# A change to a kernel

A Trainium2 kernel in raw Bass. Each change is traced through the code before it is run; then its result is given, and at the end why.

## The inputs

From the reference program:

~~~python
D_MODEL = 1024
BATCH = 1
SEQ = 512
DEPTH = 1
DEC_BATCH = 1
DEC_SEQ = 256
PAST_LEN = 128
D_MIX = D_MODEL
D_ATT = D_MIX // 2
D_CONV = D_MIX - D_ATT
ATT_HEAD_DIM = 64
N_ATT_HEADS = D_ATT // (2 * ATT_HEAD_DIM)
N_MAPS = 2 * N_ATT_HEADS
V_HEAD_DIM = 2 * ATT_HEAD_DIM
CONV_WIDTH = 3
D_IN = 3 * D_ATT + 3 * D_CONV
Q_BLOCK = 128
NUM_BUCKETS = 32
MAX_DISTANCE = 128
N_GROUPS = 4
EXPERTS_PER_GROUP = 4
N_EXPERTS = N_GROUPS * EXPERTS_PER_GROUP
TOP_K_IN_GROUP = 2
D_EXPERT = 256
PLE_DIM = 256
EPS = 1e-6
kernel_name = "hymba_diffattn_shortconv_hmoe_encoder"
_drawn_inputs = setup_inputs
def setup_inputs(seed: int = 0) -> dict:
    key = jax.random.key(seed)
    ks = jax.random.split(key, 26)
    f32 = jnp.float32
    nrm = lambda k, shape, s: jax.random.normal(k, shape, f32) * s
    gain = lambda k, shape: 1.0 + 0.02 * jax.random.normal(k, shape, f32)
    return {
        "x_prompt": nrm(ks[0], (BATCH, SEQ, D_MODEL), 1.0),
        "x_sample": nrm(ks[1], (DEC_BATCH, DEC_SEQ, D_MODEL), 1.0),
        "p_prompt": nrm(ks[2], (DEPTH, BATCH, SEQ, PLE_DIM), 1.0),
        "p_sample": nrm(ks[3], (DEPTH, DEC_BATCH, DEC_SEQ, PLE_DIM), 1.0),
        "norm_mix": gain(ks[4], (DEPTH, D_MODEL)),
        "w_in": nrm(ks[5], (DEPTH, D_MODEL, D_IN), D_MODEL ** -0.5),
        "q_norm": gain(ks[6], (DEPTH, ATT_HEAD_DIM)),
        "k_norm": gain(ks[7], (DEPTH, ATT_HEAD_DIM)),
        "lambda_q1": nrm(ks[8], (DEPTH, ATT_HEAD_DIM), 0.1),
        "lambda_k1": nrm(ks[9], (DEPTH, ATT_HEAD_DIM), 0.1),
        "lambda_q2": nrm(ks[10], (DEPTH, ATT_HEAD_DIM), 0.1),
        "lambda_k2": nrm(ks[11], (DEPTH, ATT_HEAD_DIM), 0.1),
        "attn_sub_norm": gain(ks[12], (DEPTH, V_HEAD_DIM)),
        "conv_w": nrm(ks[13], (DEPTH, CONV_WIDTH, D_CONV), CONV_WIDTH ** -0.5),
        "w_out": nrm(ks[14], (DEPTH, D_MIX, D_MODEL), D_MIX ** -0.5),
        "rel_bias": nrm(ks[15], (NUM_BUCKETS, N_MAPS), 0.1),
        "norm_ffn": gain(ks[16], (DEPTH, D_MODEL)),
        "w_group": nrm(ks[17], (DEPTH, D_MODEL, N_GROUPS), D_MODEL ** -0.5),
        "b_group": nrm(ks[18], (DEPTH, N_GROUPS), 0.01),
        "w_erouter": nrm(ks[19], (DEPTH, D_MODEL, N_EXPERTS), D_MODEL ** -0.5),
        "b_erouter": nrm(ks[20], (DEPTH, N_EXPERTS), 0.01),
        "w_gate_up": nrm(ks[21], (DEPTH, N_EXPERTS, D_MODEL, 2 * D_EXPERT), D_MODEL ** -0.5),
        "w_down": nrm(ks[22], (DEPTH, N_EXPERTS, D_EXPERT, D_MODEL), D_EXPERT ** -0.5),
        "w_ple_proj": nrm(ks[23], (DEPTH, PLE_DIM, D_MODEL), PLE_DIM ** -0.5),
        "w_ple_gate": nrm(ks[24], (DEPTH, D_MODEL, D_MODEL), D_MODEL ** -0.5),
        "ple_norm": gain(ks[25], (DEPTH, D_MODEL)),
    }
def setup_inputs(seed=0):
    import zlib
    import numpy as np
    out = dict(_drawn_inputs(seed))
    spreads = {}
    factors = {'q_norm': 3.594,
     'k_norm': 2.901,
     'lambda_k1': 8.0,
     'lambda_q2': 8.0,
     'attn_sub_norm': 4.706,
     'norm_ffn': 2.847,
     'b_group': 6.245,
     'b_erouter': 5.25,
     'ple_norm': 7.369}
    for name, (base, spread) in spreads.items():
        noise = np.random.default_rng([zlib.crc32(name.encode()), seed]).standard_normal(out[name].shape)
        drawn = base * np.exp(spread * noise) if base else spread * noise
        out[name] = __import__('jax').numpy.asarray(drawn.astype(out[name].dtype))
    for name, factor in factors.items():
        out[name] = (out[name] * factor).astype(out[name].dtype)
    return out
~~~

## The kernel

This version passes the check below. Parts that the changes do not touch are left out, as marked.

~~~python
from contextlib import ExitStack
import numpy as np
import concourse.bass as bass
from concourse import mybir
F32 = mybir.dt.float32
F32R = mybir.dt.float32r
F16 = mybir.dt.float16
I32 = mybir.dt.int32
U32 = mybir.dt.uint32
ALU = mybir.AluOpType
ACT = mybir.ActivationFunctionType
AX_X = mybir.AxisListType.X
P = 128
D = 1024
KD = D // P
SEQS = (512, 256)
TOK = sum(SEQS)
TILES = TOK // P
PROMPT_TILES = SEQS[0] // P
D_ATT = 512
HEADS = 4
MAPS = 2 * HEADS
HD = 64
VD = 128
# ... lines 25 to 33 left out
N = 512
# ... lines 35 to 42 left out
MOE_ORDER = list(range(E))
CONV_B, X_B, GATE_B, Q_B, K_B, V_B = range(6)
# ... lines 45 to 48 left out
WS = 8
RS = 6
GW = 896
REL = 1024
# ... lines 53 to 79 left out
def build(nc, x, xT, pT, w_in, w_out, w_ple, w_moe, w_gate, w_route, gains, cols, rows, rel_bias,
          consts, counts, hot, late, zeros, y_prompt, y_sample):
    bias_dram = nc.dram_tensor("bias_table", (MAPS, REL), F32, kind="Internal").ap()
# ... lines 83 to 86 left out
    with ctx:
# ... lines 88 to 94 left out
        def sb(name, shape, dt, region, off=0):
            return nc.alloc_sbuf_tensor_at(name, shape, dt, offset=at[region] + off)
# ... lines 97 to 102 left out
        W = sb("w_split", [P, WS, 2, 2, N], F32R, "W")
        RAW = sb("w_raw", [P, RS, 2, N], F32, "RAW")
        hTp = sb("h_T_prompt", [P, 2, KD, SEQS[0]], F32R, "A")
        hTs = sb("h_T_sample", [P, 2, KD, SEQS[1]], F32R, "A", 32768)
        xTr = [sb(f"x_T{j}", [P, 2, TOK], F32, r, o_) for j, (r, o_) in enumerate(
            (("R2", 0), ("R2", 6144), ("R4", 0), ("R4", 6144)))]
        xrow = [sb(f"x_row{i}", [P, D], F32, r, o_) for i, (r, o_) in enumerate(
# ... lines 110 to 122 stand in the diff
        toep = [sb("toep0", [P, 2, GW], F32, "X")] + [
            sb(f"toep{h}", [P, 2, GW], F32, "A", 7168 * (h - 1)) for h in range(1, HEADS)]
        mixA = [[sb(f"mix_att{i}_{j}", [P, HEADS, P], F32R, "A", 32768 + 4096 * i + 2048 * j)
                 for j in range(2)] for i in range(2)]
        conv_hi = [sb(f"mix_conv_hi{i}", [P, 4, P], F32R, "A", 40960 + 2048 * i) for i in range(2)]
        conv_lo = [sb(f"mix_conv_lo{i}", [P, 4, P], F32R, "R3", 4096 * i + 2048) for i in range(TILES)]
        ojunk = sb("o_junk", [P, VD], F32, "A", 31744)
        gain2 = sb("gain_ffn", [P, D], F32, "A", 45056)
        aT = [sb(f"a_T{i}", [P, N], F32, "A", 21504 + 2048 * i) for i in range(2)]
        o_tok = [sb(f"o_tok{i}", [P, N], F32, "A", 25600 + 2048 * i) for i in range(3)]
        s_sb = [[sb(f"s{i}_{m}", [P, N], F32, "TMP", 4096 * i + 2048 * m) for m in range(2)]
                for i in range(2)]
        xr = sb("x_again", [P, D], F32, "RAW")
        x2Ts = [sb("x2_T", [P, KD, P], F32, "RAW", 4096)] * (TILES - 1) + [
# ... lines 137 to 143 left out
        p_hots, q_hots = (sb(n, [P, 6, P], F16, "R1", 1536 * i)
                          for i, n in enumerate(("pair_rank_hot", "over_rank_hot")))
# ... lines 146 to 153 left out
        room = [sb(f"w_raw_room{i}", [P, 2, N], F32, "R3", 4096 * i) for i in range(6)]
# ... lines 155 to 158 left out
        xT_first = [sb(f"moe_xT_first{i}", [P, KD, P], F32R, "R3", 16384 + 4096 * i) for i in range(2)]
# ... lines 160 to 162 left out
        actT = [sb(f"moe_actT{i}", [P, 2, P], F32R, "R1", 1024 * i) for i in range(2)]
# ... lines 164 to 223 left out
        colv = sm("colv", 32)
# ... lines 225 to 233 left out
        x_rstd, x_veps = sm("x_rstd", TILES), sm("x_veps", TILES)
# ... lines 235 to 245 left out
        bank = [ctx.enter_context(nc.psum_tensor(f"bank{i}", [P, N], F32)) for i in range(8)]
# ... lines 247 to 259 left out
        a_xq, g_xr = sem("act_x_square"), sem("pool_x_rstd")
        pe_t = sem("pe_transposed")
        t_free = [sem(f"t_bank_free{i}") for i in range(4)]
        pe_acc = sem("pe_projected")
        acc_free = [sem(f"acc_bank_free{i}") for i in range(3)]
# ... lines 265 to 268 left out
        pe_b, a_b, b_st = sem("pe_bias"), sem("act_bias"), sem("bias_stored")
# ... lines 270 to 274 left out
        d_on, pe_ot, a_mix, d_mix, a_mixc, d_mixc = (sem(n) for n in (
# ... lines 276 to 313 left out
        ident = cst[:, C_ID:C_ID + P]
        def tk(i):
            return slice(i * P, (i + 1) * P)
        def f(t):
            return t.bitcast(F32)
        def slot_free(eng, u):
# ... lines 320 to 322 left out
            if v0 < OUT0:
# ... lines 324 to 326 left out
                else:
                    eng.wait_ge(pe_acc, TILES * (b + 1))
# ... lines 329 to 363 left out
        def moe_raw(unit):
# ... lines 365 to 367 left out
            if t % 3 == 1:
                src, loaded, first = raw(MOE0 + j)
# ... lines 370 to 373 left out
        def moe_hi(unit, sets=None):
            src, loaded, n = moe_raw(unit)
# ... lines 376 to 380 left out
            nc.scalar.activation(W[:, WSLOT[unit], 0], src, ACT.Copy).then_inc(hi_done, 1)
# ... lines 382 to 388 left out
        def split_hi(u):
            src, loaded, n = raw(u)
            nc.scalar.wait_ge(loaded, 16 * n)
            nc.scalar.activation(W[:, u % WS, 0], src, ACT.Copy).then_inc(hi_done, 1)
        def split_lo(u):
            nc.vector.wait_ge(hi_done, u + 1)
            nc.vector.tensor_tensor(W[:, u % WS, 1], raw(u)[0], f(W[:, u % WS, 0]),
                                    ALU.subtract).then_inc(lo_done, 1)
        def three(out, hi, lo, whi, wlo, first, last):
            nc.tensor.matmul(out, hi, whi, start=first, stop=False)
            nc.tensor.matmul(out, lo, whi, start=False, stop=False)
            return nc.tensor.matmul(out, hi, wlo, start=False, stop=last)
        def parts(i):
# ... lines 402 to 408 stand in the diff
            (h, i) for i in range(2, TILES) for h in range(HEADS)]
        NI = len(ITEMS)
        VP = PROMPT_TILES
# ... lines 412 to 427 left out
        def _(sp):
            def unit(src, u):
                dst, loaded, _ = raw(u)
                if u >= RS:
                    sp.wait_ge(lo_done, u - RS + 1)
                sp.dma_start(dst, src).then_inc(loaded, 16)
            def x_row(i):
                if i >= 3:
                    sp.wait_ge(a_xq, i - 2)
                elif i == 2:
                    sp.wait_ge(a_xh, 4)
                sp.dma_start(xrow[i % 3][:], x[tk(i)]).then_inc(xrow_ld[i % 3], 16)
            def toeplitz(h):
                src = bass.AP(bias_dram.tensor, 2 * h * REL + 1,
                              [[1, P], [REL, 2], [1, GW]])
                sp.dma_start(toep[h][:], src).then_inc(toep_ld[h], 16)
# ... lines 444 to 452 left out
            for u in range(4, PLE0):
# ... lines 454 to 457 left out
                if u == 8:
                    sp.wait_ge(a_b, 2)
                    sp.dma_start(bias_dram, bias_sb[:]).then_inc(b_st, 16)
                if u == 20:
                    sp.dma_start(cl[:], late).then_inc(late_ld, 16)
                    for j in range(2):
                        sp.dma_start(y_dram[j * TOK:j * TOK + P], zeros).then_inc(late_ld, 16)
                    sp.wait_ge(b_st, 16)
                    sp.wait_ge(a_xq, TILES)
                    toeplitz(0)
            sp.wait_ge(pe_acc, TILES * V_B + VP)
            for h in range(1, HEADS):
                toeplitz(h)
            sp.wait_ge(pe_acc, 36)
            sp.dma_start(gain2[:], gains[1]).then_inc(gain2_ld, 16)
            def x_again(i):
# ... lines 474 to 477 left out
                sp.dma_start(xr[:], x[tk(i)]).then_inc(xr_ld, 16)
            def store_h2(i):
                if i < TILES - 1:
                    sp.wait_ge(d_h2, 2 * i + 2)
                    sp.dma_start(h2_dram[tk(i)], h2[i % 2][:]).then_inc(h_st[i % 2], 16)
                    return
                for half in range(2):
                    c = slice(half * N, (half + 1) * N)
                    sp.wait_ge(a_x2, TILES + 2 + half)
                    sp.dma_start(h2_dram[tk(i), c], h2_last[:, c]).then_inc(h_st[i % 2], 16)
# ... lines 488 to 492 left out
            def store_x2(i):
                sp.dma_start(x2_dram[tk(i)], x2[i][:]).then_inc(x2_st, 16)
            def moe_unit(unit):
                t, j = unit
                dst, loaded, _ = moe_raw(unit)
                if t > LAST:
                    src = w_gate[j]
                else:
                    src = w_moe[MOE_ORDER[t - 1], j]
# ... lines 502 to 504 left out
                sp.dma_start(dst, src).then_inc(loaded, 16)
# ... lines 506 to 537 left out
            def set_unit(src, j):
                sp.dma_start(RAW[:, (MOE0 + j) % RS], src[j]).then_inc(lp_ld[j], 16)
            n = sp.value_load(trips[0:1, 0:1], min_val=1, max_val=OVER_TILES + 1)
            src = expert(0)
# ... lines 542 to 549 left out
            with sp.Fori(0, n) as i:
                src = expert(i + 1)
# ... lines 552 to 554 left out
                src = expert(i)
# ... lines 556 to 573 left out
            def x2_again(i):
                sp.wait_ge(lo_done, MOE0 + AT[(LAST - 1 if i < 4 else LAST), i] + 1)
                sp.dma_start(x2[i][:], x2_dram[tk(i)]).then_inc(room_ld[i], 16)
# ... lines 577 to 606 left out
            for i in range(TILES):
# ... lines 608 to 613 left out
                dst = y_prompt[tk(i)] if i < PROMPT_TILES else y_sample[tk(i - PROMPT_TILES)]
# ... lines 615 to 620 left out
        def _(pool):
# ... lines 622 to 624 left out
            def inv_root(ss, n, e):
                steps[0] += 1
                pool.tensor_scalar(ss, ss, e, None, ALU.add).then_inc(g_sum, 1)
                pool.wait_ge(g_sum, steps[0])
                return pool.tensor_tensor(ss, ss, mhalf[:, 0:n], ALU.pow)
            pool.wait_ge(a_xq, TILES)
            pool.tensor_scalar(x_veps[:], x_rstd[:], EPS, EPS, ALU.add, ALU.mult).then_inc(g_xr, 1)
            inv_root(x_rstd[:], TILES, EPS).then_inc(g_xr, 1)
# ... lines 633 to 653 left out
            pool.tensor_scalar(x2_part[:], x2_part[:], EPS, None, ALU.add).then_inc(g_sum, 1)
            pool.wait_ge(g_sum, steps[0] - 1)
            pool.wait_ge(a_x2, TILES + 1)
            last = x2_ssq[:, TILES - 1:TILES]
            pool.tensor_tensor(last, last, x2_part[:], ALU.add).then_inc(g_sum, 1)
            pool.wait_ge(g_sum, steps[0])
            pool.tensor_tensor(last, last, mhalf[:, 0:1], ALU.pow).then_inc(g_x2, 1)
            def fetch(buf, rows_, loaded):
                pool.indirect_dma_start(buf[:], None, h2_dram,
                                        bass.IndirectOffsetOnAxis(ap=rows_, axis=0),
                                        bounds_check=TOK - 1, oob_is_err=False).then_inc(loaded, 16)
# ... lines 665 to 725 left out
        def _(act):
            act.dma_start(colv[:, 0:15 + 2 * KD], cols).then_inc(gain_ld, 16)
            def x_hi(k):
# ... lines 729 to 732 left out
                act.activation(hTp[:, 0, k], xTr[k // 2][:, k % 2, 0:SEQS[0]], ACT.Copy,
                               scale=colv[:, 23 + k:24 + k]).then_inc(a_xh, 1)
            def x_hi_sample(k):
                act.activation(hTs[:, 0, k], xTr[k // 2][:, k % 2, SEQS[0]:TOK], ACT.Copy,
                               scale=colv[:, 23 + k:24 + k]).then_inc(a_xh, 1)
            def x_square(i):
                act.wait_ge(xrow_ld[i % 3], 16 * (i // 3 + 1 + (i % 3 > 0)))
                act.activation(xrow[i % 3][:], xrow[i % 3][:], ACT.Square, scale=D ** -0.5,
                               accum_out=x_rstd[:, i:i + 1]).then_inc(a_xq, 1)
# ... lines 742 to 748 left out
            act.activation(W[:, 0, 0, 0], RAW[:, 0, 0], ACT.Copy).then_inc(a_xh, 1)
# ... lines 750 to 752 left out
            act.activation(W[:, 0, 0, 1], RAW[:, 0, 1], ACT.Copy).then_inc(hi_done, 1)
# ... lines 754 to 774 left out
            act.wait_ge(g_xr, 2)
            def exps(w):
                nk = keys(ITEMS[w][1])[1]
                for m in range(2):
                    act.wait_ge(d_s, 2 * w + m + 1)
                    s = s_sb[w % 2][m][:, 0:nk]
                    act.activation(s, s, ACT.Exp, bias=mn[:, 2 * w + m:2 * w + m + 1], scale=-1.0,
                                   accum_out=Z[:, 2 * w + m:2 * w + m + 1]).then_inc(a_e, 1)
# ... lines 783 to 787 left out
            def v_out(i):
                n = TILES * V_B + i
                act.wait_ge(pe_acc, n + 1)
                act.activation(v[:, i], bank[n % 3][:], ACT.Copy,
                               scale=x_rstd[:, i:i + 1]).then_inc(acc_free[n % 3], 1)
            for b in range(6):
                for i in range(TILES if b < V_B else VP):
# ... lines 795 to 813 stand in the diff
                        if r >= 1:
                            act.wait_ge(d_ss, r)
                        act.activation(sq_tmp[:], bank[n % 3][:], ACT.Square).then_inc(a_sq, 1)
# ... lines 817 to 827 stand in the diff
                    next_unit(b, i)
                if b == CONV_B:
                    for half in range(2):
                        act.wait_ge(pe_b, half + 1)
                        act.activation(bias_sb[:, half * N:(half + 1) * N], bank[6 + half][0:MAPS],
                                       ACT.Copy, scale=-1.0).then_inc(a_b, 1)
                    act.wait_ge(dch, 4)
                    act.activation(lam[:, 0:2], lam[:, 0:2], ACT.Exp).then_inc(a_lam, 1)
            def evac_aT(w):
# ... lines 837 to 840 left out
                act.activation(aT[w % 2][:, 0:nk], bank[7][:, 0:nk], ACT.Copy).then_inc(a_at, 1)
            def o_out(w):
                h, i = ITEMS[w]
                o_, z = bank[0][:, 0:VD], rz[:, 2 * w:2 * w + 1]
# ... lines 845 to 848 left out
                act.activation(o_tok[i % 3][:, h * VD:(h + 1) * VD], o_, ACT.Copy, scale=z).then_inc(a_o, 1)
                if w >= 1:
                    act.wait_ge(a_o, 2 * w)
                act.activation(ojunk[:], o_, ACT.Square, scale=z,
                               accum_out=o_ssq[:, c:c + 1]).then_inc(a_o, 1)
            def mix_hi(i):
# ... lines 855 to 857 left out
                act.activation(mixA[i % 2][0][:], bank[7][:].rearrange("p (k t) -> p k t", k=4),
                               ACT.Copy, scale=gs[:]).then_inc(a_mix, 1)
# ... lines 860 to 866 stand in the diff
                if i == 0:
                    act.wait_ge(lo_done, PLE0)
                elif i >= 2:
                    act.wait_ge(h_st[i % 2], 16 * (i // 2))
                act.activation(h2[i % 2][:], x2[i][:], ACT.Square, scale=D ** -0.5,
                               accum_out=ss).then_inc(a_x2, 1)
            def x2T_out(i, half, b=7):
                act.wait_ge(pe_h2, 2 * i + half + 1)
                if i == 0:
                    act.wait_ge(lo_done, PLE0)
                elif half == 0:
# ... lines 878 to 884 stand in the diff
                for half in range(2):
                    if w - 1 - half in H2_AT:
# ... lines 887 to 890 left out
                    slot_free(act, LATE_UNITS[w])
                    split_hi(LATE_UNITS[w])
# ... lines 893 to 898 stand in the diff
                    split_conv_hi(0)
                if w in SPLIT_AT:
# ... lines 901 to 903 left out
            def first_hi(j):
# ... lines 905 to 907 left out
                act.activation(W[:, WSLOT[1, j], 0], first_raw[j][:], ACT.Copy).then_inc(lp_hi, 1)
            def last_stats(half):
                c = slice(half * N, (half + 1) * N)
# ... lines 911 to 922 left out
            act.activation(pTs[0][:], p_raw[:], ACT.Copy).then_inc(a_p, 1)
# ... lines 924 to 931 left out
            for half in range(2):
                c = slice(half * N, (half + 1) * N)
                act.wait_ge(d_h2, 2 * (TILES - 1) + half + 1)
                act.activation(h2_last[:, c], h2_last[:, c], ACT.Copy,
                               scale=x2_ssq[:, TILES - 1:TILES]).then_inc(a_x2, 1)
            def ple_out(i):
                for half in range(2):
                    act.wait_ge(pe_ple, 2 * i + half + 1)
                    act.activation(ple[i][:, half * N:(half + 1) * N], bank[PLE_BANK[i][half]][:],
                                   ACT.Copy).then_inc(a_ple, 1)
# ... lines 942 to 970 left out
            def y_out(t):
# ... lines 972 to 975 left out
                for half in range(2):
                    act.wait_ge(pe_y, 2 * t - 1 + half)
                    act.activation(yb[t % 2][:, half], bank[4 + half][:], ACT.Copy).then_inc(a_y, 1)
            def loop_hi(i, j):
                act.wait_ge(lp_ld[j], i * 16 + 16)
                act.activation(W[:, WSLOT[1, j], 0], RAW[:, (MOE0 + j) % RS], ACT.Copy).then_inc(lp_hi, 1)
# ... lines 982 to 990 left out
            with act.Fori(0, n) as i:
# ... lines 992 to 997 left out
                act.activation(act32[:], bank[3][:, 0:DE].rearrange("p (k t) -> p k t", k=2),
                               ACT.Copy).then_inc(lp_aat, 1)
                loop_hi(i, 3)
                act.wait_ge(lp_free, i + 1)
                for half in range(2):
                    act.wait_ge(lp_y, i * 2 + (half + 1))
                    act.activation(yb[0][:, half], bank[4 + half][:], ACT.Copy).then_inc(lp_ay, 1)
# ... lines 1005 to 1015 left out
            act.activation(act_first[:], bank[3][:, 0:DE].rearrange("p (k t) -> p k t", k=2),
                           ACT.Copy).then_inc(a_aT2, 1)
# ... lines 1018 to 1044 left out
            def x3T_hi(i, halves=(0, 1)):
                for half in halves:
                    act.wait_ge(pe_x3, 2 * i + half + 1)
                    act.activation(x3T[i % 2][0][:, 4 * half:4 * half + 4], bank[6 + half][:].rearrange(
                        "p (k t) -> p k t", k=4), ACT.Copy).then_inc(a_x3, 1)
            act.wait_ge(pe_late, 1)
            act.activation(late_hotT[:], bank[7][:, 0:2 * P].rearrange("p (e t) -> p e t", e=2),
                           ACT.Copy).then_inc(a_late, 1)
# ... lines 1053 to 1068 left out
            for i in range(TILES):
                if i + 1 < TILES:
                    x3T_hi(i + 1)
                for q, (b, c0, c1) in enumerate(PIECES[i]):
                    act.wait_ge(pe_g, 2 * i + q + 1)
                    if i >= 1:
                        act.wait_ge(d_out, 2 * (i - 1) + c0 // N + 1)
                    act.activation(sig[:, c0:c1], bank[b][:, 0:c1 - c0], ACT.Sigmoid).then_inc(a_g2, 1)
        @block.vector
        def _(dve):
            steps = [0]
            def link(ins):
                steps[0] += 1
                ins.then_inc(dch, 1)
                dve.wait_ge(dch, steps[0])
# ... lines 1084 to 1114 left out
            for j in range(2):
                ins = dve.tensor_tensor_reduce(lamv[:, 2 * j * HD:(2 * j + 1) * HD],
                                               lamv[:, 2 * j * HD:(2 * j + 1) * HD],
                                               lamv[:, (2 * j + 1) * HD:(2 * j + 2) * HD], 1.0, 0.0,
                                               ALU.mult, ALU.add, lam[:, j:j + 1])
                link(ins)
            link(dve.tensor_scalar(gs[:], colv[:, 2:3], (1.0 - LAMBDA_INIT) * VD ** 0.5, None, ALU.mult))
            link(dve.tensor_tensor(wr[:], wr[:], colv[:, 15:15 + KD].unsqueeze(2).broadcast_to(
# ... lines 1123 to 1134 stand in the diff
                if b == Q_B:
                    ins = dve.tensor_scalar(qT[i][:], tbank(m), colv[:, 0:1], -HD ** -0.5,
                                            ALU.mult, ALU.mult)
                else:
                    ins = dve.tensor_scalar(kT[:, :, tk(i)], tbank(m), colv[:, 1:2], None, ALU.mult)
                ins.then_inc(t_free[m % 4], 1)
            def scores(w):
                h, i = ITEMS[w]
                nk = keys(i)[1]
                qt = i if i < PROMPT_TILES else i - PROMPT_TILES
# ... lines 1145 to 1149 left out
                for m in range(2):
                    dve.wait_ge(pe_s, 2 * w + m + 1)
                    dve.tensor_tensor_reduce(s_sb[w % 2][m][:, 0:nk],
                                             bank[3 + 2 * (w % 2) + m][:, 0:nk],
                                             toep[h][:, m, c0:c0 + nk], 1.0, 3.0e38,
                                             ALU.add, ALU.min,
                                             mn[:, 2 * w + m:2 * w + m + 1]).then_inc(d_s, 1)
            def combine(w):
# ... lines 1158 to 1162 left out
                                              op0=ALU.mult, op1=ALU.mult))
                s0, s1 = (s_sb[w % 2][m][:, 0:nk] for m in range(2))
                dve.scalar_tensor_tensor(out=s0, in0=s1, scalar=ratio[:, w:w + 1], in1=s0,
# ... lines 1166 to 1188 stand in the diff
                        dve.reduce_sum(ss, sq_tmp[:].rearrange("p (m d) -> p m d", m=MAPS),
                                       AX_X).then_inc(d_ss, 1)
                        if i >= 1:
                            qk_out(b, i - 1)
                        dve.wait_ge(a_sd, r + 1)
# ... lines 1194 to 1207 stand in the diff
                        scores(0)
                    elif b == V_B and i == 3:
# ... lines 1210 to 1231 stand in the diff
                    link(dve.tensor_scalar(lam[:, 2:3], lam[:, 2:3], LAMBDA_INIT, None, ALU.subtract))
            def o_norm(i):
                ot = o_tok[i % 3][:].rearrange("p (h d) -> p h d", h=HEADS)
                rs = o_ssq[:, HEADS * i:HEADS * (i + 1)]
                dve.wait_ge(g_os, i + 1)
                dve.tensor_tensor(ot, ot, rs.unsqueeze(2).broadcast_to([P, HEADS, VD]),
# ... lines 1238 to 1244 left out
            def x2_sum(i, half):
# ... lines 1246 to 1248 left out
                dve.tensor_tensor(x2[i][:, c], bank[1 + half][:], xr[:, c], ALU.add).then_inc(d_x2, 1)
# ... lines 1250 to 1277 left out
            def tile_hots(i):
# ... lines 1279 to 1292 left out
                dve.tensor_tensor(t_rank_hot[:], bc(cl[:, L_IOTA:L_IOTA + P].unsqueeze(1), [2, P]),
                                  bc(t_md[:].unsqueeze(2), [2, P]), ALU.is_equal).then_inc(d_hot, 1)
# ... lines 1295 to 1300 left out
            def top(i, part):
# ... lines 1302 to 1317 left out
                else:
                    best(r_O[:, 1, i], r_lem[:], r_m2[:, i:i + 1])
                    dve.tensor_tensor(r_M[:, i], r_O[:, 0, i], r_O[:, 1, i], ALU.add).then_inc(d_m, 1)
# ... lines 1321 to 1392 left out
            dve.tensor_tensor(p_hots[:], bc(cl[:, L_IOTA:L_IOTA + P].unsqueeze(1), [6, P]),
                              bc(p_rk[:].unsqueeze(2), [6, P]), ALU.is_equal).then_inc(d_hot, 1)
# ... lines 1395 to 1403 left out
            dve.tensor_tensor(src_u[:, main], val_f[:, main], sec_f[:, main], ALU.add).then_inc(d_tab, 1)
# ... lines 1405 to 1476 left out
            dve.tensor_tensor(src_u[:, over], val_f[:, over], sec_f[:, over], ALU.add).then_inc(d_tab, 1)
# ... lines 1478 to 1534 left out
            def x3_first(half):
# ... lines 1536 to 1538 left out
                h_ = slice(half * N, (half + 1) * N)
                link(dve.scalar_tensor_tensor(out=ga[1][:, h_], in0=ga[1][:, h_], scalar=wgt[:, 0:1],
                                              in1=x2[0][:, h_], op0=ALU.mult, op1=ALU.add))
                dve.scalar_tensor_tensor(out=ga[1][:, h_], in0=gb[1][:, h_],
                                         scalar=wgt[:, TILES:TILES + 1], in1=ga[1][:, h_],
                                         op0=ALU.mult, op1=ALU.add).then_inc(d_x3, 1)
            def x3(q):
# ... lines 1546 to 1548 left out
                for half in range(2):
                    h_ = slice(half * N, (half + 1) * N)
# ... lines 1551 to 1583 left out
            for i in range(TILES):
# ... lines 1585 to 1590 left out
                for q, (_, c0, c1) in enumerate(PIECES[i]):
                    c = slice(c0, c1)
                    dve.wait_ge(a_g2, 2 * i + q + 1)
                    if i >= 1:
                        dve.wait_ge(o_st[c0 // N], 16 * i)
# ... lines 1596 to 1598 left out
                    dve.tensor_tensor(outb[:, c], outb[:, c], x2[i][:, c],
                                      ALU.add).then_inc(d_out, 1)
# ... lines 1601 to 1605 left out
        def _(pe):
            def turn(out, src, k, inc, first=0):
                for q in range(k):
                    ins = pe.transpose(out[:, q * P:(q + 1) * P], src[:, (first + q) * P:(first + q + 1) * P],
                                       ident)
                ins.then_inc(inc, 1)
            def turn_back(out, src, inc):
                for q in range(4):
                    ins = pe.matmul(out[:, q * P:(q + 1) * P], src[:, q * P:(q + 1) * P],
                                    cst[:, C_J:C_J + P], start=True, stop=True)
                ins.then_inc(inc, 1)
# ... lines 1617 to 1624 stand in the diff
                k0, nk = keys(i)
                if w >= 2:
                    pe.wait_ge(d_s, 2 * (w - 1))
                for c in range(0, nk, 256):
                    for m in range(2):
                        r = slice(m * HD, (m + 1) * HD)
# ... lines 1631 to 1651 left out
            def out_part(i, half, ks, hi, lo):
                for k in ks:
# ... lines 1654 to 1661 left out
                    elif i == TILES - 1 and k % 2:
                        ins.then_inc(w_used, 1)
            def conv_part(i, half, ks=range(4)):
# ... lines 1665 to 1667 left out
                out_part(i, half, ks, conv_hi[i % 2], conv_lo[i])
            def att_part(i, half, ks=range(4, KD)):
                pe.wait_ge(d_mix, i + 1)
                out_part(i, half, ks, *mixA[i % 2])
            pe.wait_ge(dch, 2)
            for _ in range(10):
# ... lines 1674 to 1684 stand in the diff
                        if i == k == 0:
                            continue
                        if i == 0:
                            pe.wait_ge(d_xl, 2 * k + 2)
                            if k > 0:
# ... lines 1690 to 1699 stand in the diff
                        ins.then_inc(w_used, 1)
            pe.wait_ge(c_ld, 16 * 7)
            for half in range(2):
                pe.matmul(bank[6 + half][0:MAPS], relb[0:BUCKETS, :], hot_sb[:, half * N:(half + 1) * N],
                          start=True, stop=True).then_inc(pe_b, 1)
            def project(b, i, ks):
                n = TILES * b + i
                if ks[0] == 0 and n >= 3:
                    pe.wait_ge(acc_free[n % 3], n // 3)
                h_, q = parts(i)
                for k in ks:
                    u = 4 * b + k // 2
# ... lines 1712 to 1719 stand in the diff
                        ins.then_inc(w_used, 1)
            for b in range(1, 6):
# ... lines 1722 to 1731 stand in the diff
                            turn_back(out, src, pe_t)
                        else:
                            turn(out, src, 4, pe_t)
                    if b == V_B and i % 2:
                        if i == 1:
                            for m in range(TJ[Q_B] + 2, TJ[K_B] + TILES):
                                t_ready(pe, m)
# ... lines 1739 to 1771 left out
            for n in range(TILES * V_B + 1, TILES * V_B + VP):
                pe.wait_ge(acc_free[n % 3], n // 3 + 1)
            for w in range(1, NI + 1):
                if w == 5:
                    for n in range(34, 36):
                        pe.wait_ge(acc_free[n % 3], n // 3 + 1)
# ... lines 1778 to 1889 left out
            def raw_down(half, a, done):
# ... lines 1891 to 1893 left out
                ins.then_inc(done, 1)
# ... lines 1895 to 2006 left out
def kernel(**inputs):
# ... lines 2008 to 2017 left out
    conv = a["conv_w"][0].reshape(3, 4, P).transpose(2, 0, 1).reshape(P, 12)
    cst, hot, late = constants()
    data = {
        "x": x,
        "xT": x.T.reshape(4, 2, P, TOK).transpose(0, 2, 1, 3),
        "pT": p.T.reshape(2, P, TOK).transpose(1, 0, 2),
        "w_in": units(w_in),
        "w_out": units(np.roll(a["w_out"][0], D_ATT, axis=0)),
# ... lines 2026 to 2059 left out
~~~

## The check

Each version is built for the chip and then run in the instruction-level simulator with its race detector on. The run must end, and the outputs must be finite and agree with the reference within bounds. A version can fail by a data race, a semaphore race, a deadlock, NaN or inf, wrong values, a read of memory that it has not written, or a refusal by the build. The simulator fills memory that was never written with NaN and refuses most reads of bytes that still belong to an earlier tile. The race detector takes semaphore waits and drains, with what follows from them, as order. Queue order serves between TensorE's matmuls and transposes, except in the row-tile case below; on another engine it does not order a compute instruction's write after an earlier compute instruction's read, whatever the distance. It also counts as data races, when nothing orders them, two engines on one PSUM bank and 32-partition quadrant, reads included; two matmuls from different row tiles of one tiling mode into one bank and quadrant; and two Pool instructions in which different Q7 cores both read or both write the same 16 partitions, the cores being counted from each operand's start partition. A wait on an engine's compute instruction covers its earlier compute instructions. Most reads of SBUF or PSUM bytes last written under another tensor's name are refused, padding included.

## Change 1, to the kernel above

~~~diff
--- before.py
+++ after.py
@@ -110,13 +110,18 @@
             (("X", 3072), ("R3", 8192), ("TMP", 0)))]
         tok_tmp = [sb(f"tok_tmp{i}", [P, N], F32, "TMP", 2048 * i) for i in range(2)]
         sq_tmp = sb("sq_tmp", [P, N], F32, "TMP", 4096)
-        u_tok = sb("u_tok", [P, TILES, N], F32, "R1")
+        cT = sb("c_T", [P, 4, TOK], F32, "R1")
         uT = sb("u_T", [P, 4, TOK], F32, "R2")
         convT = sb("conv_T", [P, 4, TOK], F32, "R1")
         kT = sb("k_T", [P, HEADS, TOK], F32, "R2")
         v = sb("v_tok", [P, TILES, N], F32, "R1")
         qT = [sb(f"q_T{i}", [P, HEADS, P], F32, "R3", 4096 * i) for i in range(TILES)]
-        gc = [sb(f"conv_out{i}", [P, 4, P], F32, "R3", 4096 * i + 2048) for i in range(TILES)]
+        gcs = sb("conv_out", [P, TILES, 2, 4, P], F32, "R3")
+        gc = [gcs[:, i, 1] for i in range(TILES)]
+        rs = [sb("row_scale_prompt", [P, SEQS[0]], F32, "R4"),
+              sb("row_scale_sample", [P, SEQS[1]], F32, "R4", 4096)]
+        rs2 = [sb("row_scale2_prompt", [P, SEQS[0]], F32, "R4", 8192),
+               sb("row_scale2_sample", [P, SEQS[1]], F32, "R4", 5120)]
         x2 = [sb(f"x2_{i}", [P, D], F32, "R3", 4096 * i) for i in range(TILES)]
         hot_sb = sb("hot_sb", [BUCKETS, REL], F32, "R3")
         bias_sb = sb("bias_sb", [MAPS, REL], F32, "R3", 4096)
@@ -402,7 +407,23 @@
             return (hTp, i) if i < PROMPT_TILES else (hTs, i - PROMPT_TILES)
         def t_ready(eng, m):
             eng.wait_ge(t_free[m % 4], m // 4 + 1)
-        TJ = {X_B: 0, GATE_B: 6, Q_B: 12, K_B: 18}
+        TJ = {Q_B: 0, K_B: 6}
+        def span(i):
+            return ((slice(i, i + 1), slice(0, SEQS[0]), 0) if i < 4 else
+                    (slice(2 * i - 8, 2 * i - 6), slice(SEQS[0], TOK), 1))
+        def across(out, i, k, w, first, last):
+            for c in range(*span(i)[0].indices(4)):
+                if i < 4:
+                    o_, xh, xl = out[:], hTp[:, 0, k], hTp[:, 1, k]
+                else:
+                    o_, xh, xl = (out[:, (c % 2) * SEQS[1]:(c % 2 + 1) * SEQS[1]], hTs[:, 0, k],
+                                  hTs[:, 1, k])
+                once = i < 4 or c % 2 == 0
+                done = i < 4 or c % 2 == 1
+                nc.tensor.matmul(o_, w[:, 0, k % 2, tk(c)], xh, start=first and once, stop=False)
+                nc.tensor.matmul(o_, w[:, 0, k % 2, tk(c)], xl, start=False, stop=False)
+                ins = nc.tensor.matmul(o_, w[:, 1, k % 2, tk(c)], xh, start=False, stop=last and done)
+            return ins
         def keys(i):
             return (0, SEQS[0]) if i < PROMPT_TILES else (SEQS[0], SEQS[1])
         ITEMS = [(0, 0), (0, 1), (1, 0), (2, 0), (3, 0), (1, 1), (2, 1), (3, 1)] + [
@@ -795,19 +816,14 @@
                     n = TILES * b + i
                     if b == CONV_B:
                         act.wait_ge(pe_acc, n + 1)
-                        act.activation(u_tok[:, i], bank[n][:], ACT.Copy,
-                                       scale=x_rstd[:, i:i + 1]).then_inc(acc_free[n % 3], 1)
-                    elif b == X_B:
-                        m = TJ[b] + i
-                        act.wait_ge(pe_t, m + 1)
-                        act.activation(uT[:, :, tk(i)], bank[3 + m % 4][:].rearrange(
-                            "p (k t) -> p k t", k=4), ACT.Copy).then_inc(t_free[m % 4], 1)
-                    elif b == GATE_B:
-                        act.wait_ge(pe_acc, n + 1)
-                        if i >= 2:
-                            act.wait_ge(pe_t, TJ[b] + i - 1)
-                        act.activation(tok_tmp[i % 2][:], bank[n % 3][:], ACT.Copy,
-                                       scale=x_rstd[:, i:i + 1]).then_inc(acc_free[n % 3], 1)
+                        cs, ts, sample = span(i)
+                        act.activation(cT[:, cs, ts], bank[n][:].rearrange("p (c t) -> p c t", c=1 + sample),
+                                       ACT.Copy).then_inc(acc_free[n % 3], 1)
+                    elif b == X_B and i == 1:
+                        act.wait_ge(pe_b, 3)
+                        for func, dst in ((ACT.Square, rs2), (ACT.Copy, rs)):
+                            for q in range(2):
+                                act.activation(dst[q][:], bank[3 + q][:, 0:SEQS[q]], func).then_inc(a_b, 1)
                     elif b in (Q_B, K_B):
                         r = n - TILES * Q_B
                         act.wait_ge(pe_acc, n + 1)
@@ -817,11 +833,11 @@
                         act.wait_ge(d_ss, r + 1)
                         act.activation(qk_ss[:, 8 * r:8 * r + 8], qk_ss[:, 8 * r:8 * r + 8], ACT.Sqrt,
                                        bias=x_veps[:, i:i + 1], scale=1.0 / HD).then_inc(a_sd, 1)
-                    else:
+                    elif b == V_B:
                         if i == 0:
                             table(ACT.Exp, 1)
-                            for m in range(TJ[GATE_B] + 2, TJ[GATE_B] + TILES):
-                                t_ready(act, m)
+                            for j in range(3):
+                                act.wait_ge(acc_free[j], 2 * GATE_B + 2)
                         v_out(i)
                         if i == 2:
                             exps(0)
@@ -860,7 +876,7 @@
             def split_conv_hi(i):
                 if i >= 2:
                     act.wait_ge(pe_wo, 2 * (i - 2) + 2)
-                act.activation(conv_hi[i % 2][:], gc[i][:], ACT.Copy).then_inc(a_mixc, 1)
+                act.activation(conv_hi[i % 2][:], gc[i], ACT.Copy).then_inc(a_mixc, 1)
             def x2_stats(i):
                 ss = x2_ssq[:, i:i + 1]
                 act.wait_ge(d_x2, 2 * i + 2)
@@ -878,7 +894,6 @@
                     act.wait_ge(pe_r, i)
                 act.activation(x2Ts[i][:, 4 * half:4 * half + 4], bank[b][:].rearrange(
                     "p (k t) -> p k t", k=4), ACT.Copy).then_inc(a_h2, 1)
-            exps(1)
             for w in range(1, NI + 1):
                 if w - 1 in O_AT:
                     mix_hi(O_AT[w - 1])
@@ -893,6 +908,8 @@
                 if 2 <= w < NI:
                     exps(w)
                 evac_aT(w - 1)
+                if w == 1:
+                    exps(1)
                 if w == 4:
                     v_out(4)
                     v_out(5)
@@ -1123,12 +1140,44 @@
                 [P, KD, ROUTES]), ALU.mult))
             def tbank(m):
                 return bank[3 + m % 4][:].rearrange("p (k t) -> p k t", k=4)
-            def gate_mul(i):
-                m = TJ[GATE_B] + i
-                dve.wait_ge(pe_t, m + 1)
+            def conv(i, n):
+                cs, ts, sample = span(i)
+                c_ = cT[:, cs, ts]
+                wide = [1 + sample, SEQS[sample]]
+                if i == 0:
+                    dve.wait_ge(a_b, 6)
+                dve.wait_ge(acc_free[i % 3], i // 3 + 1)
+                link(dve.tensor_tensor(c_, c_, rs2[sample][:].unsqueeze(1).broadcast_to([P] + wide), ALU.mult))
+                dve.wait_ge(pe_acc, n + 1)
+                dve.tensor_tensor(uT[:, cs, ts], bank[n % 3][:].rearrange("p (c t) -> p c t", c=1 + sample),
+                                  c_, ALU.mult).then_inc(acc_free[n % 3], 1)
+                dve.wait_ge(acc_free[n % 3], n // 3 + 1)
+                s0, e0 = ts.start, ts.stop
+                for c in range(*cs.indices(4)):
+                    link(dve.tensor_scalar(convT[:, c, ts], uT[:, c, ts], colv[:, 3 + 4 + c:4 + 4 + c],
+                                           None, ALU.mult))
+                    for tap, dst, src in ((0, (s0 + 1, e0), (s0, e0 - 1)),
+                                          (2, (s0, e0 - 1), (s0 + 1, e0))):
+                        link(dve.scalar_tensor_tensor(
+                            out=convT[:, c, dst[0]:dst[1]], in0=uT[:, c, src[0]:src[1]],
+                            scalar=colv[:, 3 + 4 * tap + c:4 + 4 * tap + c],
+                            in1=convT[:, c, dst[0]:dst[1]], op0=ALU.mult, op1=ALU.add))
+                link(dve.tensor_tensor(convT[:, cs, ts], convT[:, cs, ts],
+                                       rs[sample][:].unsqueeze(1).broadcast_to([P] + wide), ALU.mult))
+            def gate_mul(i, n):
+                cs, ts, sample = span(i)
+                dve.wait_ge(pe_acc, n + 1)
                 if i == 0:
                     dve.wait_ge(b_st, 16)
-                dve.tensor_tensor(gc[i][:], tbank(m), convT[:, :, tk(i)], ALU.mult).then_inc(t_free[m % 4], 1)
+                if sample:
+                    out = gcs[:, 4:6, 1, cs].rearrange("p t c n -> p c t n")
+                    a, b_ = (bank[n % 3][:].rearrange("p (c t n) -> p c t n", c=2, t=2),
+                             convT[:, cs, ts].rearrange("p c (t n) -> p c t n", t=2))
+                else:
+                    out = gcs[:, 0:4, 1, i]
+                    a, b_ = (bank[n % 3][:].rearrange("p (t n) -> p t n", t=4),
+                             convT[:, i, ts].rearrange("p (t n) -> p t n", t=4))
+                dve.tensor_tensor(out, a, b_, ALU.mult).then_inc(acc_free[n % 3], 1)
             def qk_out(b, i):
                 m = TJ[b] + i
                 dve.wait_ge(pe_t, m + 1)
@@ -1166,23 +1215,20 @@
                                          op0=ALU.mult, op1=ALU.add).then_inc(d_a, 1)
             def split_conv_lo(i):
                 dve.wait_ge(a_mixc, i + 1)
-                dve.tensor_tensor(conv_lo[i][:], gc[i][:], f(conv_hi[i % 2][:]),
+                dve.tensor_tensor(conv_lo[i][:], gc[i], f(conv_hi[i % 2][:]),
                                   ALU.subtract).then_inc(d_mixc, 1)
             for b in range(6):
                 for i in range(TILES if b < V_B else VP):
                     n = TILES * b + i
                     if b == X_B:
-                        if i == 0:
-                            dve.wait_ge(g_xr, 2)
-                        dve.wait_ge(pe_acc, n + 1)
-                        dve.scalar_tensor_tensor(out=u_tok[:, i], in0=bank[n % 3][:],
-                                                 scalar=x_rstd[:, i:i + 1], in1=u_tok[:, i],
-                                                 op0=ALU.mult, op1=ALU.mult).then_inc(acc_free[n % 3], 1)
+                        conv(i, n)
+                    elif b == GATE_B:
+                        gate_mul(i, n)
                     elif b in (Q_B, K_B):
                         r = n - TILES * Q_B
                         ss = qk_ss[:, 8 * r:8 * r + 8]
                         if r == 0:
-                            gate_mul(TILES - 1)
+                            dve.wait_ge(a_xq, TILES)
                         elif i == 0:
                             qk_out(Q_B, TILES - 1)
                         dve.wait_ge(a_sq, r + 1)
@@ -1194,14 +1240,10 @@
                         link(dve.reciprocal(ss, ss))
                         if r >= 2:
                             dve.wait_ge(pe_t, TJ[Q_B] + r - 1)
-                        else:
-                            dve.wait_ge(pe_t, TJ[GATE_B] + 5 + r)
                         dve.tensor_tensor(tok_tmp[i % 2][:].rearrange("p (m d) -> p m d", m=MAPS),
                                           bank[n % 3][:].rearrange("p (m d) -> p m d", m=MAPS),
                                           ss.unsqueeze(2).broadcast_to([P, MAPS, HD]),
                                           ALU.mult).then_inc(acc_free[n % 3], 1)
-                    elif b == GATE_B and i >= 1:
-                        gate_mul(i - 1)
                     elif b == V_B and i == 0:
                         qk_out(K_B, TILES - 1)
                     elif b == V_B and i == 2:
@@ -1210,22 +1252,6 @@
                         combine(0)
                     if b > CONV_B and i < 4:
                         split_lo(4 * (b + 1) + i)
-                if b == X_B:
-                    for m in range(TJ[X_B] + 2, TJ[X_B] + 6):
-                        t_ready(dve, m)
-                    for c in range(4):
-                        link(dve.tensor_scalar(convT[:, c], uT[:, c], colv[:, 3 + 4 + c:4 + 4 + c],
-                                               None, ALU.mult))
-                        s0 = 0
-                        for s in SEQS:
-                            e0 = s0 + s
-                            for tap, dst, src in ((0, (s0 + 1, e0), (s0, e0 - 1)),
-                                                  (2, (s0, e0 - 1), (s0 + 1, e0))):
-                                link(dve.scalar_tensor_tensor(
-                                    out=convT[:, c, dst[0]:dst[1]], in0=uT[:, c, src[0]:src[1]],
-                                    scalar=colv[:, 3 + 4 * tap + c:4 + 4 * tap + c],
-                                    in1=convT[:, c, dst[0]:dst[1]], op0=ALU.mult, op1=ALU.add))
-                            s0 = e0
                 if b == CONV_B:
                     dve.wait_ge(a_lam, 1)
                     link(dve.tensor_tensor(lam[:, 2:3], lam[:, 1:2], lam[:, 0:1], ALU.subtract))
@@ -1617,8 +1643,8 @@
             def t_bank(m):
                 if m >= 4:
                     pe.wait_ge(t_free[m % 4], m // 4)
-                elif m == 3:
-                    pe.wait_ge(a_b, 2)
+                elif m == 0:
+                    pe.wait_ge(a_b, 6)
                 return bank[3 + m % 4]
             def scores(w):
                 h, i = ITEMS[w]
@@ -1674,11 +1700,11 @@
                 pe.matmul(bank[7][:], warm[:, 0:P], warm[:, P:5 * P], start=True, stop=True)
             w = W[:, 0]
             pe.wait_ge(a_xh, 2)
-            pe.matmul(bank[0][:], hTp[:, 0, 0, tk(0)], w[:, 0, 0], start=True, stop=False)
+            pe.matmul(bank[0][:], w[:, 0, 0, tk(0)], hTp[:, 0, 0], start=True, stop=False)
             pe.wait_ge(d_xl, 1)
-            pe.matmul(bank[0][:], hTp[:, 1, 0, tk(0)], w[:, 0, 0], start=False, stop=False)
+            pe.matmul(bank[0][:], w[:, 0, 0, tk(0)], hTp[:, 1, 0], start=False, stop=False)
             pe.wait_ge(d_xl, 2)
-            pe.matmul(bank[0][:], hTp[:, 0, 0, tk(0)], w[:, 1, 0], start=False, stop=False)
+            pe.matmul(bank[0][:], w[:, 1, 0, tk(0)], hTp[:, 0, 0], start=False, stop=False)
             for u, i, ks in ([(0, i, (k,)) for k in range(2) for i in range(TILES)]
                              + [(u, i, (2 * u, 2 * u + 1)) for u in range(1, 4) for i in range(TILES)]):
                     for k in ks:
@@ -1690,10 +1716,7 @@
                                 pe.wait_ge(lo_done, u + 1)
                         elif i == PROMPT_TILES:
                             pe.wait_ge(d_xl, 2 * k + 3)
-                        w = W[:, u]
-                        h_, q = parts(i)
-                        ins = three(bank[i][:], h_[:, 0, k, tk(q)], h_[:, 1, k, tk(q)],
-                                    w[:, 0, k % 2], w[:, 1, k % 2], k == 0, k == KD - 1)
+                        ins = across(bank[i], i, k, W[:, u], k == 0, k == KD - 1)
                     if u == 3:
                         ins.then_inc(pe_acc, 1)
                     elif i == TILES - 1 and k % 2:
@@ -1712,8 +1735,11 @@
                     if i == 0 and k % 2 == 0:
                         pe.wait_ge(lo_done, u + 1)
                     w = W[:, u % WS]
-                    ins = three(bank[n % 3][:], h_[:, 0, k, tk(q)], h_[:, 1, k, tk(q)],
-                                w[:, 0, k % 2], w[:, 1, k % 2], k == 0, k == KD - 1)
+                    if b in (X_B, GATE_B):
+                        ins = across(bank[n % 3], i, k, w, k == 0, k == KD - 1)
+                    else:
+                        ins = three(bank[n % 3][:], h_[:, 0, k, tk(q)], h_[:, 1, k, tk(q)],
+                                    w[:, 0, k % 2], w[:, 1, k % 2], k == 0, k == KD - 1)
                     if k == KD - 1:
                         ins.then_inc(pe_acc, 1)
                     elif i == TILES - 1 and k % 2:
@@ -1722,10 +1748,19 @@
                 for i in range(TILES if b < V_B else VP):
                     n = TILES * b + i
                     project(b, i, range(KD))
+                    if n == TILES * X_B:
+                        pe.wait_ge(g_xr, 2)
+                        pe.wait_ge(acc_free[0], 2)
+                        pe.wait_ge(acc_free[1], 2)
+                        for t in range(TILES):
+                            ins = pe.matmul(bank[3 + t // PROMPT_TILES][:, tk(t % PROMPT_TILES)],
+                                            x_rstd[:, t:t + 1].broadcast_to([P, P]), ident,
+                                            start=True, stop=True)
+                        ins.then_inc(pe_b, 1)
                     pb, pi = divmod(n - 1, TILES)
                     if n >= 1 and pb in TJ:
                         m = TJ[pb] + pi
-                        src = u_tok[:, pi] if pb == X_B else tok_tmp[pi % 2]
+                        src = tok_tmp[pi % 2]
                         out = t_bank(m)
                         pe.wait_ge(acc_free[(n - 1) % 3], (n - 1) // 3 + 1)
                         if pb == Q_B:
~~~

### Trace

1. Hunks in order.
- Allocation: `u_tok` becomes `cT` [P,4,768] in R1. `gc` becomes views of `gcs` [P,6,2,4,128] at R3+0. New `rs`, `rs2` in R4.
- `TJ` becomes {Q_B:0, K_B:6}; new `span` and `across` (weights stationary, h moving).
- ACT: CONV_B copies bank[n] into `cT`. At X_B i=1 banks 3 and 4 go into `rs2`, `rs`, with `a_b` rising 3..6. The GATE_B branch is removed. V_B waits on `acc_free[j] >= 6`.
- `gc[i][:]` becomes `gc[i]`; `exps(1)` moves after `evac_aT(0)`.
- DVE: new `conv`, new `gate_mul`; at r=0 a wait on `a_xq`; the old convolution block and the waits on `g_xr`, `t_free`, `pe_t` (gate) are removed.
- PE: `t_bank` waits `a_b >= 6` at m=0; operands swapped; six broadcast matmuls into banks 3 and 4, with `pe_b` rising to 3.

2. Space. In R4, `rs[0]` is 0..2048, `rs[1]` 4096..5120, `rs2[1]` 5120..6144, `rs2[0]` 8192..10240. They are disjoint and lie inside the range used by `x_T2` and `x_T3` (0..12288). `gcs` is 6·2·4·128·4 = 24576 bytes; `gcs[:, i, 1]` sits at 4096·i+2048, as before. `cT` is 12288 bytes, the size of `u_tok`.

3. Are `rs`/`rs2` written over live `x_T`? ACT reads of `xTr` come earlier on ACT. The lo split produces `d_xl`, which PE waits on in the CONV_B loop before the matmul raising `pe_b` to 3, and ACT waits `pe_b >= 3`. The lines that increment `d_xl` are left out. For ACT's own reads, the lo parts need the hi parts, so the chain plausibly covers them; the printed lines show no conflict.

4. PSUM flags in `across`, sample tiles. For i=4, c=2·4−8=0,1. At k=0, c=0 has start=True and writes columns 0..256; c=1 has start=False and writes 256..512. The Trainium skill, page "PSUM — Partial Sum Buffer", states that a first matmul clears the written-bits of the whole bank on the quadrants it writes, and later groups on disjoint columns overwrite. M=128 covers all four quadrants, so c=1 overwrites at k=0 and both accumulate afterwards. For i=5, c=2,3 behave alike. In the broadcast, each matmul has start=True and nothing accumulates; earlier data stay.

5. Broadcast value. out[m,n] = Σ_k x_rstd[k,t]·ident[k,n] = x_rstd[n,t], a row of per-token scales. t=0..3 fill bank 3, t=4,5 fill bank 4 columns 0..256, matching `bank[3+q][:, 0:SEQS[q]]`. The stationary operand has step 0 along the free dimension; the Trainium skill does not say whether the build accepts that, which stays a risk.

6. Banks 3 and 4 before the broadcast. ACT increments `acc_free[n%3]` for n=0..5, so `acc_free[0]` = 2 after n=3 and `acc_free[1]` = 2 after n=4. PE waits for both. Could another increment meet them? DVE's n=6 increment needs `a_b >= 6`, which needs this matmul, so none can. `g_xr >= 2` orders the read of `x_rstd`; ACT waits the same value before its loop, so no cycle forms.

7. `conv` counts. i=0,n=6: `acc_free[0] >= 1` (cT chunk of n=0 written), `pe_acc >= 7`, increment to 3, wait 6//3+1 = 3. Is the value before it surely 2? `a_b >= 6` covers all earlier ACT instructions, including the six CONV_B copies. i=5,n=11: wait `acc_free[2] >= 2`, increment to 4, wait 11//3+1 = 4. PE n=9 waits `acc_free[0] >= 3`, met by n=6. PE n=7 waits `acc_free[1] >= 2`, n=8 waits `acc_free[2] >= 2`. The bias matmul readers use banks 6 and 7 only. GATE_B n=12..17 lift each counter to 6, which is `2*GATE_B+2`. Later counts are unchanged.

8. Deadlock through `split_lo`? ACT at X_B i=0 calls `next_unit`, then waits `pe_b >= 3`. PE reaches it after `project(X_B,0)`, needing `lo_done` up to 8, units 4..7, split before X_B on DVE in left-out lines as in the old order. DVE `conv(0)` waits `a_b >= 6`, supplied by ACT at i=1. If `next_unit(X_B,0)` waits for slot 0 (unit 8), it needs `pe_acc >= 6` or `w_used`, already met. No cycle is shown.

9. Names in R1. `cT` and `convT` share bytes with the same layout. `conv(i)` writes `convT[:, c, ts]` over the `cT` chunk it has read; the wait on `acc_free[n%3]` covers that read. Later i read other `cT` chunks (i=4: c=0,1, tokens 512..768), untouched by the prompt writes. All reads use the name last written. `uT` in R2 over `x_T0/1`: `pe_acc` orders it. Each dependent DVE op in `conv` passes through `link`, or for the `uT` product through the wait on `acc_free[n%3]`; the last link precedes `gate_mul`.

10. Arithmetic. uT = (x·W)·(c·W)·rstd², equal to the old product of two scaled factors. The gate needs rstd of the output token, applied to `convT` after the taps. `gate_mul` prompt: out [P,4 tiles,128] of chunk i; sample: [P,c,t,n] on all three operands. Values agree.

11. Names in R3. `gcs` half 1 is written by `gate_mul` and read as `gc[i]`; `qT[i]` writes only half 0. `conv_lo[i]` overwrites as before. `hot_sb` (0..4096) and `bias_sb` (4096..8192) are covered by `b_st >= 16`. `xrow[1]` at R3+8192..12288 overlaps tile 2 half 1; its last ACT use precedes `a_b >= 6`. `split_conv_hi` reads `gc` after ACT waits `acc_free >= 6`.

12. Transposes. m=0 uses bank 3 after `a_b >= 6`, covering ACT's reads of banks 3 and 4; banks 5 and 6 were read earlier on ACT, also covered. m=0..11; `pe_t >= r−1` for r≥2 frees `tok_tmp`. For r=0,1, `tok_tmp` overlaps `xrow[2]` (TMP+0), covered by `a_xq >= 6`. `kT` overwrites `uT` after many links. `v` overwrites `convT` after `acc_free >= 6`. ACT's `sq_tmp` then DVE's bank read keeps its `a_sq`/`a_sd` chain.

13. `exps(1)` moved. It waits `d_s >= 3,4` from DVE `scores(1)`; `evac_aT(0)` now precedes it, needing PE's transposes of `combine(0)`, which needs `exps(0)` only. `a_e` order stays 0,1,2, since `exps(2)` comes at w=2. A cycle would need PE or DVE to wait on `a_e >= 4` before item 0's transposes; those lines are left out. Moving a wait later on ACT removes rather than adds blocking before `evac_aT(0)`.

14. SP's `a_b >= 2` could be met only by the two bias copies first, since ACT's increments 3..6 come later on the same engine; PE's `pe_b` 1,2 precede 3 on TensorE.

15. No fault follows from the printed lines. The riskiest new access is the broadcast matmul into banks 3 and 4, closed by `pe.wait_ge(acc_free[0], 2)` and `pe.wait_ge(acc_free[1], 2)`, with the step-0 stationary operand and the two groups in one bank as remaining risks. The forecast is a pass.

Verdict before the run: it passes the check (chance of passing: 66 in 100).

### Result

The version passed the check. It also gave the right result on a Trainium2 chip.

## Why change 1 passed

A near version read memory that it had not written, or went out of bounds:

~~~text
RuntimeError: Attempt to read data for sbuf tensor conv_out0_74 (id: 31) accessed memory that's potentially conflicting with
  - conv_outs_80 (line 96, 
~~~

From that version to this one:

~~~diff
--- before.py
+++ after.py
@@ -117,6 +117,6 @@
         v = sb("v_tok", [P, TILES, N], F32, "R1")
         qT = [sb(f"q_T{i}", [P, HEADS, P], F32, "R3", 4096 * i) for i in range(TILES)]
-        gc = [sb(f"conv_out{i}", [P, 4, P], F32, "R3", 4096 * i + 2048) for i in range(TILES)]
-        gcs = sb("conv_outs", [P, TILES, 2, 4, P], F32, "R3")
+        gcs = sb("conv_out", [P, TILES, 2, 4, P], F32, "R3")
+        gc = [gcs[:, i, 1] for i in range(TILES)]
         rs = [sb("row_scale_prompt", [P, SEQS[0]], F32, "R4"),
               sb("row_scale_sample", [P, SEQS[1]], F32, "R4", 4096)]
@@ -877,5 +877,5 @@
                 if i >= 2:
                     act.wait_ge(pe_wo, 2 * (i - 2) + 2)
-                act.activation(conv_hi[i % 2][:], gc[i][:], ACT.Copy).then_inc(a_mixc, 1)
+                act.activation(conv_hi[i % 2][:], gc[i], ACT.Copy).then_inc(a_mixc, 1)
             def x2_stats(i):
                 ss = x2_ssq[:, i:i + 1]
@@ -1216,5 +1216,5 @@
             def split_conv_lo(i):
                 dve.wait_ge(a_mixc, i + 1)
-                dve.tensor_tensor(conv_lo[i][:], gc[i][:], f(conv_hi[i % 2][:]),
+                dve.tensor_tensor(conv_lo[i][:], gc[i], f(conv_hi[i % 2][:]),
                                   ALU.subtract).then_inc(d_mixc, 1)
             for b in range(6):
~~~

The easiest place to break is the convolution output in R3. The new `gate_mul` writes across tiles through one tensor: `gcs[:, 0:4, 1, i]` for the prompt and `gcs[:, 4:6, 1, cs]` for the sample. The readers, `split_conv_hi` on ACT and `split_conv_lo` on DVE, take one tile each as `gc[i]`.

The deciding rule comes from the check's text: most reads of bytes last written under another tensor's name are refused. The line that keeps it right is `gc = [gcs[:, i, 1] for i in range(TILES)]`. Each `gc[i]` is then a view of `conv_out`, at 4096·i + 2048 bytes, so writer and readers use one name.

The near version kept six separate tensors `conv_out{i}` at those same offsets, beside `conv_outs`. The message names exactly this pair: a read of `conv_out0_74` conflicting with `conv_outs_80`. The message does not name the instruction. It is likely `split_conv_hi(0)`, because `split_conv_lo(0)` first waits for `a_mixc`.

Addresses and waits are the same in both versions, so the refusal concerns names, not order; the near version on a chip is not run. The order itself comes from ACT's `act.wait_ge(acc_free[j], 2 * GATE_B + 2)`, value 6, reached after the `gate_mul` trips n = 15, 16, 17.

The trace in hindsight. The forecast was right. Step 11 decided it: `gcs` half 1 is written by `gate_mul` and read as `gc[i]`, one name. Step 11's statement that the last ACT use of `xrow[1]` precedes `a_b >= 6` is true but given without its proof: the calls of `x_square` are left out, yet ACT waits `g_xr >= 2` before its loop, and Pool raises `g_xr` only after `a_xq >= 6`. Steps 3, 8 and 13 also rested on left-out lines. Step 15 ranked the broadcast matmul riskiest, not the naming in R3. The result settles the open doubts: the build accepts the step-0 stationary operand, the two groups in one bank pass the check, and moving `exps(1)` forms no cycle.

To carry over. When a change makes a writer address several tile buffers through one new, wider tensor at the same offsets, check that every later reader reaches those bytes through views of that same tensor and not through the old per-tile names.
